# A change to a kernel

A Trainium2 kernel in Tile. Each change is traced through the code before it is run; then its result is given, and at the end why.

## The inputs

From the reference program:

~~~python
D_MODEL = 1024
BATCH = 1
SEQ = 2048
DEPTH = 1
D_MIX = D_MODEL
HEAD_DIM = 64
ATTN_WIDTH = D_MIX // 2
ATTN_HEADS = ATTN_WIDTH // HEAD_DIM
CONV_DIM = D_MIX - ATTN_WIDTH
CONV_GROUPS = 8
CONV_K = 3
D_FF = 2816
BLOCK_Q = 128
EPS = 1e-6
N_MOD = 6
IN_SPLITS = (ATTN_WIDTH, 2 * ATTN_WIDTH, 3 * ATTN_WIDTH, 3 * ATTN_WIDTH + ATTN_HEADS,
             3 * ATTN_WIDTH + ATTN_HEADS + CONV_DIM, 3 * ATTN_WIDTH + ATTN_HEADS + 2 * CONV_DIM)
D_IN = 3 * ATTN_WIDTH + ATTN_HEADS + 3 * CONV_DIM
kernel_name = "hymba_fox_shortconv_convffn_adaln"
_drawn_inputs = setup_inputs
def setup_inputs(seed: int = 0) -> dict:
    key = jax.random.key(seed)
    ks = jax.random.split(key, 16)
    f32 = jnp.float32
    nrm = lambda k, shape, std: jax.random.normal(k, shape, f32) * std
    return {
        "x": nrm(ks[0], (BATCH, SEQ, D_MODEL), 1.0),
        "c": nrm(ks[1], (BATCH, D_MODEL), 1.0),
        "w_ada": nrm(ks[2], (DEPTH, D_MODEL, N_MOD * D_MODEL), 0.5 * D_MODEL ** -0.5),
        "b_ada": nrm(ks[3], (DEPTH, N_MOD * D_MODEL), 0.02),
        "norm1_g": 1.0 + nrm(ks[4], (DEPTH, D_MODEL), 0.02),
        "w_in": nrm(ks[5], (DEPTH, D_MODEL, D_IN), D_MODEL ** -0.5),
        "b_forget": jax.random.uniform(ks[6], (DEPTH, ATTN_HEADS), f32, 1.0, 4.0),
        "q_norm_g": 1.0 + nrm(ks[7], (DEPTH, HEAD_DIM), 0.02),
        "k_norm_g": 1.0 + nrm(ks[8], (DEPTH, HEAD_DIM), 0.02),
        "conv_mix_w": nrm(ks[9], (DEPTH, CONV_K, CONV_DIM), CONV_K ** -0.5),
        "w_out": nrm(ks[10], (DEPTH, D_MIX, D_MODEL), D_MIX ** -0.5),
        "norm2_g": 1.0 + nrm(ks[11], (DEPTH, D_MODEL), 0.02),
        "w_up": nrm(ks[12], (DEPTH, D_MODEL, 2 * D_FF), D_MODEL ** -0.5),
        "ffn_conv_w": nrm(ks[13], (DEPTH, CONV_K, 2 * D_FF), CONV_K ** -0.5),
        "w_down": nrm(ks[14], (DEPTH, D_FF, D_MODEL), D_FF ** -0.5),
    }
def setup_inputs(seed=0):
    import zlib
    import numpy as np
    out = dict(_drawn_inputs(seed))
    spreads = {}
    factors = {'norm1_g': 6.038,
     'q_norm_g': 200.0,
     'k_norm_g': 200.0,
     'norm2_g': 63.172,
     'b_forget': 57.136}
    for name, (base, spread) in spreads.items():
        noise = np.random.default_rng([zlib.crc32(name.encode()), seed]).standard_normal(out[name].shape)
        drawn = base * np.exp(spread * noise) if base else spread * noise
        out[name] = __import__('jax').numpy.asarray(drawn.astype(out[name].dtype))
    for name, factor in factors.items():
        out[name] = (out[name] * factor).astype(out[name].dtype)
    return out
~~~

## The kernel

This version passes the check below. Parts that the changes do not touch are left out, as marked.

~~~python
from contextlib import ExitStack
from itertools import chain
import concourse.bass as bass
import concourse.tile as tile
from concourse import mybir
from concourse.masks import make_identity
from concourse._compat import with_exitstack
F32 = mybir.dt.float32
F32R = mybir.dt.float32r
F16 = mybir.dt.float16
BF16 = mybir.dt.bfloat16
I32 = mybir.dt.int32
AF = mybir.ActivationFunctionType
ALU = mybir.AluOpType
AX = mybir.AxisListType
PSUM = bass.MemoryType.PSUM
DRAM = bass.MemoryType.DRAM
P = 128
S = 2048
D = 1024
H = 8
DH = 64
AW = 512
CD = 512
DFF = 2816
NT = S // P
KD = D // P
NPAIR = DFF // P
EPS = 1e-6
# ... lines 30 to 36 left out
HS = 1.0
LINES = 528
NTEMP = 7
# ... lines 40 to 59 left out
):
    nc = tc.nc
    V, A, G, T = nc.vector, nc.scalar, nc.gpsimd, nc.tensor
    x, c, out = x[0], c[0:1], out[0]
    w_ada, b_ada, w_in, w_out, w_up, w_down = w_ada[0], b_ada[0:1], w_in[0], w_out[0], w_up[0], w_down[0]
    b_forget, ffn_conv_w, conv_mix_w = b_forget[0:1], ffn_conv_w[0], conv_mix_w[0]
    const = ctx.enter_context(tc.tile_pool(name="const", bufs=1))
    edge = ctx.enter_context(tc.tile_pool(name="edge", bufs=1, side="right"))
    edge.tile([P, 120], F32, name="edge")
    dram = ctx.enter_context(tc.tile_pool(name="dram", bufs=1, space=DRAM))
    q_hi = dram.tile([P, 4, S], F16, name="q_hi")
    q_lo = dram.tile([P, 4, S], F16, name="q_lo")
    k_hi = dram.tile([P, 4, S], F16, name="k_hi")
    k_lo = dram.tile([P, 4, S], F16, name="k_lo")
# ... lines 74 to 78 left out
    x1_sc = [dram.tile([P, D], F32, name=f"x1_sc{i}") for i in range(NT)]
    y_sc = [dram.tile([P, S], F32, name=f"y_sc{i}") for i in range(NPAIR)]
    ident = const.tile([P, P], F32, name="ident")
# ... lines 82 to 84 left out
    ones = const.tile([P, P], F32, name="ones")
# ... lines 86 to 88 left out
    G.affine_select(out=maskb, in_=maskb, pattern=[[-1, P]], compare_op=ALU.is_ge, fill=NEG, base=0, channel_multiplier=1)
# ... lines 90 to 94 left out
    a2 = const.tile([P, KD], F32, name="a2")
    sh2 = const.tile([P, KD], F32, name="sh2")
    cact = const.tile([P, KD], F32, name="cact")
    gq = const.tile([P, 2], F32, name="gq")
    qk = cst[:, 96:102]
    rg = cst[:, 104:112]
    gates = const.tile([P, 2 * D], F32, name="gates")
# ... lines 102 to 105 left out
    vmax = const.tile([P, NT], F32, name="vmax")
    vs = const.tile([P, 1], F32, name="vs")
    vi = const.tile([P, 1], F32, name="vi")
    def rsqrt_steps(pool, v, n, tag):
        b = pool.tile([P, 16], I32, tag=tag + "b", name=tag + "b")[:, 0:n]
        y = pool.tile([P, 16], F32, tag=tag + "y", name=tag + "y")[:, 0:n]
        t = pool.tile([P, 16], F32, tag=tag + "t", name=tag + "t")[:, 0:n]
        yield V.tensor_scalar(b, v.bitcast(I32), 1, None, op0=ALU.logical_shift_right)
        yield V.tensor_scalar(y.bitcast(I32), b, -1.0, 1597463007.0, op0=ALU.mult, op1=ALU.add)
        yield V.tensor_scalar(v, v, -0.5, None, op0=ALU.mult)
        for it in range(3):
            yield V.tensor_tensor(t, y, y, op=ALU.mult)
            yield V.tensor_tensor(t, t, v, op=ALU.mult)
            yield V.scalar_tensor_tensor(v if it == 2 else y, t, 1.5, y, op0=ALU.add, op1=ALU.mult)
    def rsqrt(*args):
        for _ in rsqrt_steps(*args):
            pass
    def pool_copy(dst, src):
        G.tensor_scalar(dst, src, 1.0, 0.0, op0=ALU.mult, op1=ALU.add)
    K = tc.keep_in_program_order
    def mm3(acc, ah, al, bh, bl, first, last, pin=True):
        for a, b, st, sp in ((ah, bh, first, False), (ah, bl, False, False), (al, bh, False, last)):
            ins = T.matmul(acc, lhsT=a, rhs=b, start=st, stop=sp)
            if pin:
                K(ins)
    st = ExitStack()
    end = ctx.enter_context(ExitStack())
    with ExitStack() as ph:
        hap = tc.tile_pool(name="ha", bufs=1, side="right")
        ha = hap.__enter__()
        wpool = ph.enter_context(tc.tile_pool(name="wpool", bufs=8))
        ps_t = ph.enter_context(tc.tile_pool(name="ps_t", bufs=2, space=PSUM))
        ps_m = ph.enter_context(tc.tile_pool(name="ps_m", bufs=6, space=PSUM))
# ... lines 139 to 146 left out
        def w_slice(src, shape):
            raw = wpool.tile(shape, F32, tag="wr", name="wr", bufs=4)
            nc.sync.dma_start(raw, src)
            return w_split(raw, shape)
        def w_split(raw, shape, eng=V):
            hi, lo = [
# ... lines 153 to 158 left out
        with ExitStack() as pa:
# ... lines 160 to 167 left out
            rows = lambda v: v.rearrange("a (r k) -> (a r) k", k=P)
# ... lines 169 to 172 left out
            def load_x(ch):
                for i in range(4 * ch, 4 * ch + 4):
                    x_t.append((wap_pool if ch == 1 else ap).tile([P, D], F32, tag="x", name="x_t", bufs=4))
# ... lines 176 to 189 left out
            def modulation(j, other=()):
# ... lines 191 to 198 left out
                raw = wap_pool.tile([P, LINES], F32, tag="wvr", name="wvr", bufs=4)[:, 0 : AW + H]
                nc.sync.dma_start(raw, w_in[j * P : (j + 1) * P, 2 * AW : 3 * AW + H])
                acc = [wap_pool.tile([P, 2 * P], F32, tag=f"mo{e}", name="acc", bufs=2) for e in range(2)]
# ... lines 202 to 219 left out
                K(A.activation(
                    a1[:, j : j + 1], pmod[:, 1:2], AF.Identity,
                    bias=bg[:, j : j + 1], scale=cst[:, 48 + j : 49 + j],
                ))
                wv.append(w_split(raw, [P, AW + H], V if j % 2 else G))
            def normalize(ch):
                ss = ap.tile([P, 16], F32, tag="ss", name="ss", bufs=2)[:, 0:4]
                for t in range(4):
                    i = ch * 4 + t
                    junk = ap.tile([P, D], BF16, tag="junk", name="junk")
# ... lines 230 to 242 left out
                hf32 = ap.tile([P, 512], F32, tag="hf", name="hf32", bufs=2)
# ... lines 244 to 257 left out
            early = [[ps_m.tile([P, 512], F32, tag="mm", name="pv") for _ in range(2)] for _ in range(3)]
# ... lines 259 to 283 left out
            for ch in range(4):
# ... lines 285 to 291 left out
                for t in range(4):
# ... lines 293 to 297 left out
                    else:
                        pv = [ps_m.tile([P, 512], F32, tag="mm", name="pv") for _ in range(2)]
                        for k in range(KD):
                            value_products(pv, ch, t, k)
                            first = {3: 1, 6: 2, 11: 3}
# ... lines 303 to 326 left out
        bp = ph.enter_context(tc.tile_pool(name="bp", bufs=2))
# ... lines 328 to 333 left out
        V.tensor_tensor(e_, e_, f2, op=ALU.max)
        A.activation(e_, e_, AF.Exp, scale=-1.0)
        V.tensor_scalar(s_, e_, 2.0, None, op0=ALU.add)
        V.reciprocal(s_, s_)
        V.tensor_tensor(s_, s_, e_, op=ALU.mult)
        V.tensor_tensor(e_, s_, s_, op=ALU.mult)
# ... lines 340 to 342 left out
        V.scalar_tensor_tensor(p_, p_, 1.0, s_, op0=ALU.add, op1=ALU.mult)
        V.tensor_scalar(e_, f2, 0.0, None, op0=ALU.min)
        V.scalar_tensor_tensor(f2, p_, -2.0, e_, op0=ALU.mult, op1=ALU.add)
        tri = bp.tile(n, F32, tag="p_", name="tri", bufs=1)
        G.affine_select(out=tri, in_=ones, pattern=[[1, P]], compare_op=ALU.is_ge, fill=0.0, base=0, channel_multiplier=-1)
# ... lines 348 to 360 left out
        def running_sum():
# ... lines 362 to 364 left out
        def running_offset():
# ... lines 366 to 372 left out
        gm = bp.tile([2, 2], F32, name="gm", bufs=1)
        def largest_gains():
# ... lines 375 to 378 left out
        def gain_scales():
# ... lines 380 to 392 left out
        def largest_value():
# ... lines 394 to 398 left out
        def value_scale():
# ... lines 400 to 407 left out
        def value_tile(i):
            vt = bp.tile([P, AW], F32, tag="tf", name="vt")
            nc.sync.dma_start(vt, v_sc[i * P : (i + 1) * P, :])
            def split():
                vo = bp.tile([P, H, P], F16, tag="th", name="vo")
                v3 = vt.rearrange("p (h d) -> p h d", d=DH)
                A.activation(vo[:, :, 0:DH], v3, AF.Copy, scale=vs)
                V.scalar_tensor_tensor(vo[:, :, DH:P], v3, vs, vo[:, :, 0:DH], op0=ALU.mult, op1=ALU.subtract)
                nc.sync.dma_start(
                    v16_sc[:, i * P : (i + 1) * P, :, :].rearrange("r p a d -> p r a d"),
                    vo.rearrange("p (r a) d -> p r a d", a=2),
                )
            return split
        splits = []
        def value_tiles(i):
            if splits:
# ... lines 424 to 430 stand in the diff
                for j in range(4):
                    K(T.transpose(
                        pt[:, j * P : (j + 1) * P], qn[:, 2 * j : 2 * j + 2, :].rearrange("p h d -> p (h d)"), ident
                    ))
                tf = bp.tile([P, 512], F32, tag="tf", name="tf")
                th = bp.tile([P, 512], F16, tag="th", name="th")
                tl = bp.tile([P, 512], F16, tag="tl", name="tl")
                A.activation(tf, pt, AF.Copy, scale=gain)
                pool_copy(th, tf)
                V.tensor_tensor(tl, tf, th, op=ALU.subtract)
                for dst, src in ((dst_hi, th), (dst_lo, tl)):
                    nc.sync.dma_start(dst[:, :, i * P : (i + 1) * P], src.rearrange("p (j n) -> p j n", j=4))
            normed = []
            for i in range(NT):
                ch, t = divmod(i, 4)
                acc = ps_m.tile([P, 512], F32, tag="mm", name="acc")
# ... lines 447 to 453 stand in the diff
                a3 = acc.rearrange("p (h d) -> p h d", d=DH)
                sq = bp.tile([P, 512], F32, tag="z", name="sq")
                A.activation(sq, acc, AF.Square)
                r = bp.tile([P, 16], F32, tag="r", name="r")[:, 0:H]
                V.tensor_reduce(r, sq.rearrange("p (h d) -> p h d", d=DH), axis=AX.X, op=ALU.add)
                V.tensor_scalar(r, r, 1.0 / DH, EPS, op0=ALU.mult, op1=ALU.add)
                rsqrt(bp, r, H, "rq")
                qn = bp.tile([P, H, DH], F32, tag="qn", name="qn")
                V.tensor_tensor(qn, a3, r.unsqueeze(2).broadcast_to([P, H, DH]), op=ALU.mult)
                normed.append((i, qn))
                if i in hooks:
# ... lines 465 to 471 stand in the diff
                    value_tiles(NT)
            return finish_last
        def modulate(m):
            col, q = ((3, 0), (4, 1), (2, 2), (5, 3))[m // 4][0] * D, m % 4
            acc = bp.tile([P, 256], F32, tag="mo", name="mo", bufs=2)
            for k in range(KD):
                wm = bp.tile([P, 256], F32, tag="wm", name="wm")
                nc.sync.dma_start(wm, w_ada[k * P : (k + 1) * P, col + q * 256 : col + (q + 1) * 256])
                if k == 0:
                    V.tensor_scalar(acc, wm, cact[:, 0:1], None, op0=ALU.mult)
                else:
                    V.scalar_tensor_tensor(acc, wm, cact[:, k : k + 1], acc, op0=ALU.mult, op1=ALU.add)
# ... lines 484 to 497 left out
            def rows():
# ... lines 499 to 504 left out
        def piece():
            if pieces:
                pieces.pop(0)()
            if taken[1] < 16:
                pieces.append(modulate(taken[1]))
# ... lines 510 to 513 left out
        def magnitudes():
            while up_tiles:
                n, t = up_tiles.pop(0)
                K(A.activation(t, t, AF.Abs, accum_out=l1[:, n : n + 1]))
                seen[0] = n + 1
# ... lines 519 to 525 stand in the diff
            t, u = [bp.tile([P, KD], F32, tag=n, name="abs", bufs=1) for n in ("p_", "s_")]
            for src, dst in ((a2, t), (sh2, u)):
                V.tensor_scalar(dst, src, -1.0, None, op0=ALU.mult)
                V.tensor_tensor(dst, dst, src, op=ALU.max)
            V.scalar_tensor_tensor(t, t, 32.0, u, op0=ALU.mult, op1=ALU.add)
            V.tensor_reduce(m[:, 0:1], t, axis=AX.X, op=ALU.max)
            V.tensor_reduce(m[:, 1:2], l1, axis=AX.X, op=ALU.max)
            yield
            pt = ps_t.tile([P, 512], F32, tag="tr", name="pt")
            K(T.transpose(pt[0:2, 0:P], m, ident))
            V.tensor_reduce(gm[:, 0:1], pt[0:2, 0:P], axis=AX.X, op=ALU.max)
            V.tensor_scalar(gm, ident[0:2, 0:2], gm[:, 0:1], None, op0=ALU.mult)
            yield
            pt = ps_t.tile([P, 512], F32, tag="tr", name="pt")
            K(T.matmul(pt[:, 0:2], lhsT=ones[0:2, :], rhs=gm, start=True, stop=True))
            r = rg[:, 0:2]
            V.tensor_scalar(r, pt[:, 0:2], 2.0**-40, 2.0**60, op0=ALU.max, op1=ALU.min)
            V.tensor_scalar(r.bitcast(I32), r.bitcast(I32), 0x7F800000, None, op0=ALU.bitwise_and)
            V.reciprocal(r, r)
            V.tensor_scalar(r.bitcast(I32), r.bitcast(I32), 0x7F800000, None, op0=ALU.bitwise_and)
            V.tensor_scalar(r, r, 4096.0, None, op0=ALU.mult)
            V.tensor_tensor(rg[:, 2:3], r[:, 0:1], r[:, 1:2], op=ALU.mult)
            V.reciprocal(rg[:, 3:4], rg[:, 2:3])
            V.tensor_scalar(a2, a2, r[:, 0:1], None, op0=ALU.mult)
# ... lines 550 to 557 stand in the diff
            tiles, steps = [], []
            load = lambda *a: steps.append(lambda: nc.sync.dma_start(*a))
            for tag, srcs in (("kh", (k_hi,)), ("qs", (q_hi, q_lo)), ("kl", (k_lo,))):
                t = sp.tile([P, S], F16, tag=tag, name=tag)
                for n, src in enumerate(srcs):
                    load(t[n * DH : (n + 1) * DH, :], src[r0:r1, pr, :])
                tiles.append(t)
            t = sp.tile([P, S], F32, tag="nf", name="nf")
            load(t, nf_sc[h].partition_broadcast(P))
            for k in (tiles[0], tiles[2]):
                steps.append(lambda k=k: K(G.tensor_scalar(k[DH:P, :], k[0:DH, :], 1.0, 0.0, op0=ALU.mult, op1=ALU.add)))
            return (*tiles, t), steps
        for j in range(4):
# ... lines 571 to 580 left out
            for ch in range(4):
                if j == 3 and ch == 2:
                    hap.__exit__(None, None, None)
                    sp = st.enter_context(tc.tile_pool(name="sp", bufs=2, side="right"))
                    head, steps = load_head(0)
                    for step in steps:
                        step()
                pr = {}
                for name in ("x", "c", "b"):
                    pr[name] = ps_m.tile([P, 512], F32, tag="mm", name="pr")
                    for k in range(KD):
                        wh, wl = w[name][k // 4]
                        mm3(pr[name], wh[:, k % 4, :], wl[:, k % 4, :], h_hi[k][ch], h_lo[k][ch], k == 0, k == KD - 1)
                        if (j, ch, k) == (0, 0, MID) and name in "xc":
                            last_q()
                    if j < 3:
                        magnitudes()
                z = bp.tile([P, LINES], F32, tag="z", name="z")[:, 0:514]
                if ch == 0:
                    G.memset(z[:, 0:2], 0.0)
                else:
                    G.tensor_copy(z[:, 0:2], zp[:, 512:514])
                A.activation(z[:, 2:514], pr["x"], AF.Copy)
                V.tensor_tensor(z[:, 2:514], z[:, 2:514], pr["c"], op=ALU.mult)
                zp = z
                if j or ch:
                    piece()
                if (j, ch) == (3, 0):
                    scales = up_scales()
                elif j == 3:
                    next(scales)
                bt = bp.tile([P, 512], F32, tag="qn", name="bt")
                A.activation(bt, pr["b"], AF.Copy)
                y = bp.tile([P, 512], F32, tag="tf", name="y")
                cw = [cst[:, 72 + 4 * m + j : 73 + 4 * m + j] for m in range(3)]
                G.tensor_scalar(y, z[:, 0:512], cw[0], None, op0=ALU.mult)
# ... lines 617 to 625 stand in the diff
        return (
            fq.tile([P, 1024], F32R, tag="hi", name="hi", bufs=4),
            fq.tile([P, 1024], F32R, tag="lo", name="lo", bufs=4),
# ... lines 629 to 705 stand in the diff
        ps_s = st.enter_context(tc.tile_pool(name="ps_s", bufs=4, space=PSUM, side="right"))
        ps_x = ph.enter_context(tc.tile_pool(name="ps_x", bufs=3, space=PSUM))
        ps_o = ph.enter_context(tc.tile_pool(name="ps_o", bufs=1, space=PSUM))
        def load_values(pr):
            v16 = cp.tile([P, NT, 2, P], F16, tag="v16", name="v16")
# ... lines 711 to 717 left out
        for h in range(H):
            for u in range(NT // 2):
                rows = [], []
# ... lines 721 to 727 left out
        def product(g):
            if len(products) > g:
                return
            while len(products) < min(g + GROUP, len(chunks)):
                h, u, _, i, c0, cw, last = chunks[len(products)]
# ... lines 733 to 741 left out
        def scores(un):
# ... lines 743 to 748 left out
            while taken[0] < len(chunks) and chunks[taken[0]][:2] == (un["h"], un["u"]):
                _, _, p, i, c0, cw, last = chunks[taken[0]]
# ... lines 751 to 765 left out
        def weights(un):
# ... lines 767 to 769 left out
            for p, (_, n, b0) in enumerate(un["parts"]):
                cols = s_t[:, b0 * P : (b0 + n) * P]
# ... lines 772 to 808 left out
        def values(un):
# ... lines 810 to 827 left out
            o = un["at"][:, NT - 1 - u : u - 1 if u else None : 2 * u + 1 - NT, (h % 2) * DH : (h % 2 + 1) * DH]
            K(V.tensor_tensor(o, po2, un["l"].unsqueeze(2).broadcast_to([P, 2, DH]), op=ALU.mult))
        def store(at, pr, chs):
            for ch in chs:
                pt = ps_x.tile([P, 512], F32, tag="x", name="pt")
                for t in range(4):
                    K(T.transpose(pt[:, t * P : (t + 1) * P], at[:, ch * 4 + t, :], ident))
                tm = cp.tile([P, 512], F32, tag="tm", name="tm", bufs=2)
                K(A.activation(tm, pt, AF.Copy, scale=vi))
                nc.sync.dma_start(m_at[pr][:, ch * 512 : (ch + 1) * 512], tm)
# ... lines 838 to 843 stand in the diff
            run = []
            if h < H:
                if u == 0:
                    steps = []
                    if h + 1 < H:
                        heads[h + 1], steps = load_head(h + 1)
                    if h % 2 == 0:
                        if h:
                            v16.append(load_values(h // 2))
                        at = cp.tile([P, NT, P], F32, tag="at", name="at")
                elif h + 1 < H:
                    steps[u - 1]()
                units.append({"h": h, "u": u, "at": at})
            for back, stage in ((1, weights), (0, scores), (2, turn), (4, values)):
                if 0 <= s - back < H * nu:
# ... lines 859 to 870 stand in the diff
                ps_d = end.enter_context(tc.tile_pool(name="ps_d", bufs=4, space=PSUM, side="right"))
            n = 0
            while run or n < 3:
                run = [g for g in run if next(g, 1) is None]
# ... lines 875 to 886 stand in the diff
    with ExitStack() as ph:
        fp = ph.enter_context(tc.tile_pool(name="fp", bufs=1))
        ps_u = ph.enter_context(tc.tile_pool(name="ps_u", bufs=3, space=PSUM))
        ps_n = ph.enter_context(tc.tile_pool(name="ps_n", bufs=1, space=PSUM))
        def temp():
            return fp.tile([P, 512], F32, tag="t2", name="t2", bufs=NTEMP)
# ... lines 893 to 944 stand in the diff
                        operand(name, k, columns(Q, 4 * n + k))
                        yield
                    continue
                b1 = columns(Q, k)
                yield
# ... lines 950 to 961 stand in the diff
        sub = lambda o, a, b: K(V.tensor_tensor(o, a, b, op=ALU.subtract))
        def high(raw, hi):
            K(A.activation(hi, raw, AF.Copy))
        def low(raw, hi, lo):
# ... lines 966 to 973 stand in the diff
                nc.sync.dma_start(
                    raw.rearrange("p (k n) -> p k n", n=P), w_up[:, ct * P : (ct + 1) * P].rearrange("(k p) n -> p k n", p=P)
                )
            (a11, a12), (a21, a22) = [[raw[:, 0:512], raw[:, 512:1024]] for raw in raws]
            pa, pb, pc, pd = [up_pair() for _ in range(4)]
            for raw in raws[::-1]:
                K(A.activation(raw, raw, AF.Copy, scale=rg[:, 1:2]))
            ops = [*halves(pa), *halves(pb), *halves(pc), halves(pd)[0]]
            s1 = temp()
            yield ops
            add(s1, a21, a22)
            sub(a21, a11, a21)
            yield
            high(raws[0], pa[0])
            yield
            low(raws[0], *pa)
            sub(a11, s1, a11)
            sub(a12, a12, a11)
            high(s1, ops[6][0])
            low(s1, *ops[6])
            yield
            high(raws[0], pb[0])
            yield
            low(raws[0], *pb)
            yield
            high(raws[1], pc[0])
            yield
            low(raws[1], *pc)
            yield
        ready = {}
        def first_weights():
            wts = up_weights(0)
            ready["ops"] = next(wts)
            ready["wts"] = wts
# ... lines 1008 to 1032 stand in the diff
                for k in range(4):
                    c = slice(k * P, (k + 1) * P)
                    bh, bl = bt[name, k]
                    for a, b, st, sp in (
                        (ah[:, c], bh, first and k == 0, False), (ah[:, c], bl, False, False), (al[:, c], bh, False, k == 3)
                    ):
                        K(T.matmul(acc, lhsT=a, rhs=b, start=st, stop=sp, skip_group_check=True))
            def keep_halo(u, ct):
                if hv == 0:
                    K(A.activation(halo[:, ct, :], u[:, 1024:1026], AF.Copy))
            def tap(u, ct):
                y = wide_temp()[:, 0:1024]
# ... lines 1045 to 1049 left out
            def finish(i, p1, Y, gate, val, yg):
# ... lines 1051 to 1053 left out
                yv = tap(val, NPAIR + i)
                keep_halo(val, NPAIR + i)
                K(A.activation(yg, yg, AF.Silu))
                taps(yv, val, NPAIR + i)
                yield
                K(V.tensor_tensor(yv, yg, yv, op=ALU.mult))
                nc.sync.dma_start(y_sc[i][:, hv * 1024 : (hv + 1) * 1024], yv)
                yield
            wts, ops = ready.pop("wts"), ready.pop("ops")
            last = None
# ... lines 1064 to 1070 stand in the diff
                if last:
# ... lines 1072 to 1078 stand in the diff
                if last:
                    next(last)
                gate, val = wide_temp(), wide_temp()
                for u, ct in ((gate, i), (val, NPAIR + i)):
                    K(A.activation(u[:, 0:2], halo[:, ct, :], AF.Copy))
                product(Y, os2, "t2", True)
                u2 = temp()
                add(u2, p1, Y)
                next(wts)
                if last:
                    next(last)
# ... lines 1090 to 1094 left out
                p5 = temp()
                K(A.activation(p5, Z, AF.Copy))
                product(Y, os3, "t3", False)
                u3 = temp()
                add(u3, p1, Y)
                add(val[:, 514:1026], u3, p5)
                product(Z, os4, "b22", False)
                next(wts)
                add(gate[:, 514:1026], u2, Z)
                yg = tap(gate, i)
                keep_halo(gate, i)
# ... lines 1106 to 1151 stand in the diff
def kernel(**inputs):
    import numpy as _np
    import concourse.bacc as _bacc
    import concourse.tile as _tile
    from concourse import mybir as _mybir
    from concourse.bass_utils import run_bass_kernel_spmd as _run
    nc = _bacc.Bacc("TRN2", target_bir_lowering=False, num_devices=1)
    arrays, args = {}, []
    for name in _INS:
        a = _np.ascontiguousarray(inputs[name])
        arrays[f"in_{name}_dram"] = a
        args.append(nc.dram_tensor(f"in_{name}_dram", a.shape, _mybir.dt.from_np(a.dtype), kind="ExternalInput").ap())
    for i, (shape, dtype) in enumerate(_OUTS):
        dt = _mybir.dt.from_np(_np.dtype(dtype))
        args.append(nc.dram_tensor(f"out_{i}_dram", shape, dt, kind="ExternalOutput").ap())
# ... lines 1167 to 1170 left out
~~~

## The check

Each version is built for the chip and then run in the instruction-level simulator with its race detector on. The run must end, and the outputs must be finite and agree with the reference within bounds. A version can fail by a data race, a semaphore race, a deadlock, NaN or inf, wrong values, a read of memory that it has not written, or a refusal by the build. The simulator fills memory that was never written with NaN and refuses most reads of bytes that still belong to an earlier tile. Tile gives a tile its slot at its first write; tiles of one tag take their slots in the order in which the code first writes them, while other ready work may be reordered; a deadlock over slots is found when the kernel is built.

## Change 1, to the kernel above

~~~diff
--- before.py
+++ after.py
@@ -424,7 +424,7 @@
                 splits.pop()()
             if i < NT:
                 splits.append(value_tile(i))
-        def project(col, gain, dst_hi, dst_lo, hooks):
+        def project(col, gain, dst_hi, dst_lo, hooks, lull):
             w = [w_slice(w_in[k * P : (k + 1) * P, col : col + AW], [P, AW]) for k in range(KD)]
             def finish(i, qn):
                 pt = ps_t.tile([P, 512], F32, tag="tr", name="pt")
@@ -447,7 +447,7 @@
                 for k in range(KD):
                     ah, al = h_hi[k][ch][:, t * P : (t + 1) * P], h_lo[k][ch][:, t * P : (t + 1) * P]
                     mm3(acc, ah, al, w[k][0], w[k][1], k == 0, k == KD - 1)
-                    if k == 3:
+                    if k == 3 and lull[0] <= i < lull[1]:
                         magnitudes()
                     if k == MID and len(normed) == 2:
                         finish(*normed.pop(0))
@@ -465,7 +465,8 @@
                     hooks[i]()
                 if col == 0:
                     value_tiles(i)
-                magnitudes()
+                if lull[0] <= i < lull[1]:
+                    magnitudes()
             def finish_last():
                 finish(*normed.pop(0))
                 if col == 0 and not normed:
@@ -519,7 +520,7 @@
             for n in range(seen[0], min(seen[0] + 1, 88)):
                 t = bp.tile([P, 512], F32, tag="wx", name="wx", bufs=1)
                 k, i = divmod(n, 11)
-                K(nc.scalar.dma_start(t, w_up[k * P : (k + 1) * P, i * 512 : (i + 1) * 512]))
+                K(nc.sync.dma_start(t, w_up[k * P : (k + 1) * P, i * 512 : (i + 1) * 512]))
                 up_tiles.append((n, t))
         def up_scales():
             m = bp.tile([P, 2], F32, name="m", bufs=1)
@@ -550,8 +551,8 @@
             V.tensor_scalar(sh2, sh2, r[:, 0:1], None, op0=ALU.mult)
             V.tensor_scalar(fcw, fcw, rg[:, 3:4], None, op0=ALU.mult)
             yield
-        last_k = project(AW, gq[:, 1:2], k_hi, k_lo, {0: largest_gains, 1: gain_scales, 3: running_sum, 5: running_offset, 7: largest_value, 9: value_scale})
-        last_q = project(0, gq[:, 0:1], q_hi, q_lo, {0: last_k, 1: last_k, 3: piece, 6: piece, 9: piece, 12: piece, 15: piece})
+        last_k = project(AW, gq[:, 1:2], k_hi, k_lo, {0: largest_gains, 1: gain_scales, 3: running_sum, 5: running_offset, 7: largest_value, 9: value_scale}, (0, 13))
+        last_q = project(0, gq[:, 0:1], q_hi, q_lo, {0: last_k, 1: last_k, 3: piece, 6: piece, 9: piece, 12: piece, 15: piece}, (2, 15))
         def load_head(h):
             pr, r0 = h // 2, (h % 2) * DH
             r1 = r0 + DH
@@ -617,9 +618,11 @@
                 V.scalar_tensor_tensor(y, z[:, 1:513], cw[1], y, op0=ALU.mult, op1=ALU.add)
                 V.scalar_tensor_tensor(y, z[:, 2:514], cw[2], y, op0=ALU.mult, op1=ALU.add)
                 V.tensor_tensor(y, y, bt, op=ALU.mult)
+                V.tensor_reduce(vmax[:, 4 * j + ch : 4 * j + ch + 1], y, axis=AX.X, op=ALU.max, apply_absolute_value=True)
                 nc.scalar.dma_start(m_cv[j][:, ch * 512 : (ch + 1) * 512], y)
     fb = end.enter_context(tc.tile_pool(name="fb", bufs=1))
-    fb.tile([P, 32], F32, name="rim")
+    rim = fb.tile([P, 32], F32, name="rim")
+    sums, om, osc, oinv = rim[:, 0:16], rim[:, 16:18], rim[:, 18:20], rim[:, 20:21]
     def raw_tile():
         return fq.tile([P, 1024], F32, tag="raw", name="raw", bufs=4)
     def pair_tiles():
@@ -629,77 +632,88 @@
         )
     def halves(tiles):
         return [[t[:, n * 512 : (n + 1) * 512] for t in tiles] for n in range(2)]
-    def split(raw, hi, lo):
-        A.activation(hi, raw, AF.Copy, scale=HS)
-        V.tensor_tensor(lo, raw, hi.bitcast(F32), op=ALU.subtract)
-        return hi, lo
     order = (4, 5, 6, 7, 0, 1, 2, 3)
-    wo, kept, src = {}, {}, {}
+    wo, kept, src, wp, mp = {}, {}, {}, {}, {}
     def load_out(n):
         hf, k = n // 8, order[n % 8]
         n0 = hf * 512
         wo[k, hf] = t = fb.tile([P, 512], F32, tag=f"wo{k}{hf}", name="wo")
         K(nc.sync.dma_start(t, w_out[k * P : (k + 1) * P, n0 : n0 + 512]))
-        return lambda: K(G.tensor_tensor(t, t, gates[:, n0 : n0 + 512], op=ALU.mult))
-    def load_mixed(Q, k):
-        cols = slice(Q * 512, (Q + 1) * 512)
+        if n == 0:
+            wo["junk"] = fb.tile([P, 1024], BF16, tag="src7", name="junk")
+        return (
+            lambda: K(G.tensor_tensor(t, t, gates[:, n0 : n0 + 512], op=ALU.mult)),
+            lambda: K(A.activation(wo["junk"][:, 0:512], t, AF.Abs, accum_out=sums[:, n : n + 1])),
+        )
+    def out_scales(pool):
+        K(V.tensor_reduce(om[:, 0:1], vmax, axis=AX.X, op=ALU.max))
+        K(V.scalar_tensor_tensor(om[:, 0:1], vi, 32768.0, om[:, 0:1], op0=ALU.mult, op1=ALU.max))
+        K(V.tensor_reduce(om[:, 1:2], sums, axis=AX.X, op=ALU.max))
+        yield
+        gm = rim[0:2, 22:24]
+        pt = pool.tile([P, 512], F32, tag="x", name="pt")
+        K(T.transpose(pt[0:2, 0:P], om, ident))
+        K(V.tensor_reduce(gm[:, 0:1], pt[0:2, 0:P], axis=AX.X, op=ALU.max))
+        K(V.tensor_scalar(gm, ident[0:2, 0:2], gm[:, 0:1], None, op0=ALU.mult))
+        yield
+        pt = pool.tile([P, 512], F32, tag="x", name="pt")
+        K(T.matmul(pt[:, 0:2], lhsT=ones[0:2, :], rhs=gm, start=True, stop=True))
+        bits = osc.bitcast(I32)
+        K(V.tensor_scalar(osc, pt[:, 0:2], 2.0**-40, 2.0**60, op0=ALU.max, op1=ALU.min))
+        K(V.tensor_scalar(bits, bits, 0x7F800000, None, op0=ALU.bitwise_and))
+        K(V.reciprocal(osc, osc))
+        K(V.tensor_scalar(bits, bits, 0x7F800000, None, op0=ALU.bitwise_and))
+        K(V.tensor_scalar(osc, osc, 16384.0, None, op0=ALU.mult))
+        K(V.tensor_tensor(oinv, osc[:, 0:1], osc[:, 1:2], op=ALU.mult))
+        K(V.reciprocal(oinv, oinv))
+        yield
+    def load_mixed(Q, i):
+        k, cols = order[i], slice(Q * 512, (Q + 1) * 512)
+        src[Q, k] = fb.tile([P, 512], F32, tag=f"src{i}", name="src")
         K(nc.sync.dma_start(src[Q, k], m_at[k][:, cols] if k < 4 else m_cv[k - 4][:, cols]))
-    def places(Q):
-        for i, k in enumerate(order):
-            if Q == 0:
-                src[Q, k] = fb.tile([P, 512], F32, tag=f"src{i}", name="src")
-            elif Q == 1:
-                src[Q, k] = fp.tile([P, 512], F32, tag=f"t{1 + i // 4}{i % 4}", name="src")
-            elif i % 2 == 0:
-                raw = raw_tile()
-                for j in range(2):
-                    src[Q, order[i + j]] = raw[:, j * 512 : (j + 1) * 512]
-    def mixed(Q, side=iter(()), at=()):
-        rows = [slice((Q * 4 + t) * P, (Q * 4 + t + 1) * P) for t in range(4)]
-        n = 0
-        if Q:
-            places(Q)
+    def scaled_pair(tile, raw, scale):
+        hi, lo = tile[:, 0:512], tile[:, 512:1024]
+        K(A.activation(hi, raw, AF.Copy, scale=scale))
+        K(V.scalar_tensor_tensor(lo, raw, scale, hi, op0=ALU.mult, op1=ALU.subtract))
+        return hi, lo
+    def prepare(Q, hf, i):
+        k = order[i]
         if Q == 0:
-            kept[0] = [raw_tile() for _ in range(4)]
-        elif Q == 1:
-            kept[1] = [wide_temp()[:, 0:D] for _ in range(4)]
-        for hf in range(2):
-            n0 = hf * 512
-            acc = [ps_d.tile([P, 512], F32, tag="d", name="acc") for _ in range(4)]
-            ops = []
-            for k in order:
-                if hf == 0 and (Q or k == 3):
-                    load_mixed(Q, k)
-                (mh, ml), (wh, wl) = halves(pair_tiles())
-                split(wo[k, hf], wh, wl)
-                split(src[Q, k], mh, ml)
-                ops.append((mh, ml, wh, wl))
-                for t in () if k == 2 else range(4):
-                    for o in ops:
-                        a, b = [m[:, t * P : (t + 1) * P] for m in o[:2]]
-                        mm3(acc[t], a, b, *o[2:], k == 4, o is ops[-1] and k == 3)
-                if k != 2:
-                    ops = []
-                n += 1
-                for _ in range(at.count(n)):
-                    next(side, None)
-                if Q < 2 and n == (2, 4)[Q]:
-                    for xp, r in zip(kept[Q], rows):
-                        K(nc.sync.dma_start(xp, x[r, :]))
-                if Q >= 2 and k == 0:
-                    kept[Q] = [temp() for _ in range(4)]
-                    for xp, r in zip(kept[Q], rows):
-                        K(nc.sync.dma_start(xp, x[r, n0 : n0 + 512]))
-                yield
-            for t in range(4):
-                xp = kept[Q][t]
-                if Q < 2:
-                    xp = xp[:, n0 : n0 + 512]
-                V.tensor_tensor(xp, acc[t], xp, op=ALU.add)
-                if Q >= 2:
-                    G.dma_start(x1_sc[Q * 4 + t][:, n0 : n0 + 512], xp)
-                elif hf:
-                    G.dma_start(x1_sc[Q * 4 + t], kept[Q][t])
+            if i % 2 == 0:
+                wp["two"] = fq.tile([P, 2048], F16, tag=("hi", "lo")[hf], name="wp", bufs=4)
+            n0 = i % 2 * 1024
+            wp[k, hf] = scaled_pair(wp["two"][:, n0 : n0 + 1024], wo[k, hf], osc[:, 1:2])
+        if hf == 0:
+            mp[Q, k] = scaled_pair(fb.tile([P, 1024], F16, tag=f"wo{k}{Q % 2}", name="mp"), src[Q, k], osc[:, 0:1])
+            if Q < 3:
+                load_mixed(Q + 1, i)
+    def mixed():
+        todo = [(Q, hf, i) for Q in range(4) for hf in range(2) for i in range(8)]
+        ready = 0
+        for n, (Q, hf, i) in enumerate(todo):
+            n0, k = hf * 512, order[i]
+            rows = [slice((Q * 4 + t) * P, (Q * 4 + t + 1) * P) for t in range(4)]
+            while ready < min(n + 3, 64):
+                prepare(*todo[ready])
+                ready += 1
+            if hf == 0 and i == 2:
+                kept[Q] = [wide_temp()[:, 0:D] if Q == 1 else raw_tile() for _ in range(4)]
+                for xp, r in zip(kept[Q], rows):
+                    K(nc.sync.dma_start(xp, x[r, :]))
+            if i == 0:
+                acc = [ps_d.tile([P, 512], F32, tag="d", name="acc") for _ in range(4)]
+            if i != 6:
+                for t in range(4):
+                    for e in (i,) if i < 7 else (6, 7):
+                        a, b = [m[:, t * P : (t + 1) * P] for m in mp[Q, order[e]]]
+                        mm3(acc[t], a, b, *wp[order[e], hf], e == 0, e == 7)
+            if i == 7:
+                for t in range(4):
+                    xp = kept[Q][t][:, n0 : n0 + 512]
+                    K(V.scalar_tensor_tensor(xp, acc[t], oinv, xp, op0=ALU.mult, op1=ALU.add))
+                    if hf:
+                        G.dma_start(x1_sc[Q * 4 + t], kept[Q][t])
+            yield
     with ExitStack() as ph:
         cs = ph.enter_context(tc.tile_pool(name="cs", bufs=6))
         cp = ph.enter_context(tc.tile_pool(name="cp", bufs=2))
@@ -838,6 +852,7 @@
                 yield
         units = []
         slow = []
+        gated = []
         nu = NT // 2
         for s in range(H * nu + 8):
             h, u = divmod(s, nu)
@@ -859,12 +874,12 @@
                     run.append(stage(units[s - back]))
             if s >= 16 and s % 16 in (0, 4):
                 slow.append(store(units[s - 5]["at"], (s - 16) // 16, (0, 3) if s % 16 == 0 else (1, 2)))
-            if s % 4 == 0 and s < H * nu:
-                gated = load_out(s // 4)
-            if s == (H - 1) * nu:
-                places(0)
+            if s % 2 == 0 and 28 <= s < 60:
+                gated.append(load_out((s - 28) // 2))
             if (H - 1) * nu <= s < H * nu - 1:
-                load_mixed(0, order[s - (H - 1) * nu])
+                load_mixed(0, s - (H - 1) * nu)
+            if s == 61:
+                slow.append(out_scales(ps_x))
             if s == H * nu:
                 st.close()
                 fq = end.enter_context(tc.tile_pool(name="fq", bufs=2, side="right"))
@@ -875,12 +890,15 @@
                 n += 1
                 if n == 3:
                     slow = [g for g in slow if next(g, 1) is None]
-            if s % 4 == 2 and s < H * nu:
-                gated()
+            if 28 <= s < 60 and s % 2:
+                gated[-1][0]()
+            if 30 <= s <= 60 and s % 2 == 0:
+                gated[(s - 30) // 2][1]()
             if s == H * nu:
-                first = mixed(0)
+                load_mixed(0, 7)
+                mix = mixed()
             if s >= H * nu:
-                next(first)
+                next(mix)
         for g in slow:
             for _ in g:
                 pass
@@ -893,52 +911,53 @@
         def wide_temp():
             return fp.tile([P, 1040], F32, tag="w4", name="w4", bufs=5)[:, 0:1026]
         def add_gated(acc, gate, src, dst):
-            xp = temp()
-            nc.sync.dma_start(xp, src)
             g = temp()
-            V.tensor_tensor(g, acc, gate, op=ALU.mult)
-            V.tensor_tensor(xp, xp, g, op=ALU.add)
-            nc.sync.dma_start(dst, xp)
+            K(V.tensor_tensor(g, acc, gate, op=ALU.mult))
+            K(V.tensor_tensor(src, src, g, op=ALU.add))
+            nc.sync.dma_start(dst, src)
         bt = {}
         def operand(name, k, raw):
             both = fp.tile([P, 1024], F16, tag=f"{name}{k}", name=name)
             bt[name, k] = hi, lo = both[:, 0:512], both[:, 512:1024]
-            A.activation(hi, raw, AF.Copy)
-            V.tensor_tensor(lo, raw, hi, op=ALU.subtract)
-        diff = lambda o, a, b: V.tensor_tensor(o, a, b, op=ALU.subtract)
+            K(A.activation(hi, raw, AF.Copy))
+            K(V.tensor_tensor(lo, raw, hi, op=ALU.subtract))
+        diff = lambda o, a, b: K(V.tensor_tensor(o, a, b, op=ALU.subtract))
         xn = {}
         def columns(Q, k):
             pt = ps_n.tile([P, 512], F32, tag="n", name="pt")
             for t in range(4):
                 K(T.transpose(pt[:, t * P : (t + 1) * P], xn[Q][t][:, k * P : (k + 1) * P], ident))
             h = temp()
-            A.activation(h, pt, AF.Identity, bias=sh2[:, k : k + 1], scale=a2[:, k : k + 1])
+            K(A.activation(h, pt, AF.Identity, bias=sh2[:, k : k + 1], scale=a2[:, k : k + 1]))
             return h
         def last_operands(Q, k):
             b21, t2 = bt["b21", k], bt["t2", k]
             t4 = temp()
             diff(t4, b21[0], t2[0])
             diff(t4, t4, t2[1])
-            V.tensor_tensor(t4, t4, b21[1], op=ALU.add)
+            K(V.tensor_tensor(t4, t4, b21[1], op=ALU.add))
             operand("t4", k, t4)
         def norm2(Q):
             if Q == 0:
                 fp.tile([P, 96], F32, name="rim2")
             ss = fp.tile([P, 16], F32, tag="ss", name="ss", bufs=2)[:, 0:4]
             xn[Q] = kept[Q] if Q < 2 else [wide_temp()[:, 0:D] for _ in range(4)]
+            if Q >= 2:
+                for t in range(4):
+                    K(nc.sync.dma_start(xn[Q][t], x1_sc[Q * 4 + t]))
+                yield
             for t in range(4):
-                if Q >= 2:
-                    nc.sync.dma_start(xn[Q][t], x1_sc[Q * 4 + t])
                 junk = fp.tile([P, D], BF16, tag="t2", name="junk", bufs=NTEMP)
-                A.activation(junk, xn[Q][t], AF.Square, accum_out=ss[:, t : t + 1])
-            V.tensor_scalar(ss, ss, 1.0 / D, EPS, op0=ALU.mult, op1=ALU.add)
-            rsqrt(fp, ss, 4, "r")
+                K(A.activation(junk, xn[Q][t], AF.Square, accum_out=ss[:, t : t + 1]))
+                if t % 2:
+                    yield
+            K(V.tensor_scalar(ss, ss, 1.0 / D, EPS, op0=ALU.mult, op1=ALU.add))
+            for ins in rsqrt_steps(fp, ss, 4, "r"):
+                K(ins)
             for t in range(4):
-                if Q < 2:
-                    G.tensor_scalar(xn[Q][t], xn[Q][t], ss[:, t : t + 1], 0.0, op0=ALU.mult, op1=ALU.add)
-                else:
-                    V.tensor_scalar(xn[Q][t], xn[Q][t], ss[:, t : t + 1], None, op0=ALU.mult)
-            yield
+                K(V.tensor_scalar(xn[Q][t], xn[Q][t], ss[:, t : t + 1], None, op0=ALU.mult))
+                if t % 2:
+                    yield
             for k in range(4):
                 if Q % 2 == 0:
                     for n, name in enumerate(("b11", "b21")):
@@ -950,12 +969,15 @@
                 b2, t3 = columns(Q, 4 + k), temp()
                 operand("b22", k, b2)
                 diff(t3, b2, b1)
+                yield
                 for e in bt["b11", k]:
                     diff(b1, b1, e)
                 operand("t1", k, b1)
+                yield
                 diff(b2, b2, b1)
                 operand("t2", k, b2)
                 operand("t3", k, t3)
+                yield
                 last_operands(Q, k)
                 yield
         add = lambda o, a, b: K(V.tensor_tensor(o, a, b, op=ALU.add))
@@ -966,8 +988,9 @@
             K(V.tensor_tensor(lo, raw, hi, op=ALU.subtract))
         used = [0]
         def up_pair():
+            n, j = divmod(used[0], 4)
             used[0] += 1
-            return [fb.tile([P, 1024], F16, tag=f"wo{order[(used[0] - 1) % 8]}{e}", name="pair") for e in range(2)]
+            return [fb.tile([P, 1024], F16, tag=f"wo{order[2 * j + e]}{n % 2}", name="pair") for e in range(2)]
         def up_weights(i):
             raws = [raw_tile() if i else fp.tile([P, 1024], F32, tag="first", name="raw", bufs=2) for _ in range(2)]
             for raw, ct in zip(raws, (i, NPAIR + i)):
@@ -1008,25 +1031,28 @@
             for _ in range(5):
                 next(wts)
                 yield
-        def first_pairs(Q):
-            raws = [load_pair(Q, 0, i) for i in range(3)]
-            yield
-            for i, raw in enumerate(raws):
-                ready[i] = split_pair(raw)
-                yield
-            while True:
-                yield
-        def load_pair(Q, hf, i):
+        def load_pair(n, i):
+            Q, hf = divmod(n, 2)
             raw = raw_tile()
-            nc.sync.dma_start(raw[:, 0:512], y_sc[i][:, Q * 512 : (Q + 1) * 512])
-            nc.sync.dma_start(raw[:, 512:1024], w_down[i * P : (i + 1) * P, hf * 512 : (hf + 1) * 512])
+            K(nc.sync.dma_start(raw[:, 0:512], y_sc[i][:, Q * 512 : (Q + 1) * 512]))
+            K(nc.sync.dma_start(raw[:, 512:1024], w_down[i * P : (i + 1) * P, hf * 512 : (hf + 1) * 512]))
             return raw
         def split_pair(raw):
             hi, lo = pair_tiles()
-            K(A.activation(hi, raw, AF.Copy, scale=HS))
+            K(A.activation(hi, raw, AF.Copy))
             K(V.tensor_tensor(lo, raw, hi.bitcast(F32), op=ALU.subtract))
             y, wd = halves((hi, lo))
             return (*y, *wd)
+        raws, pairs = {}, {}
+        def first_pairs(hv):
+            for i in range(3):
+                raws[4 * hv, i] = load_pair(4 * hv, i)
+            yield
+            for i in range(3):
+                pairs[4 * hv, i] = split_pair(raws.pop((4 * hv, i)))
+                yield
+            while True:
+                yield
         def up(hv):
             def product(acc, pair, name, first):
                 ah, al = pair
@@ -1064,7 +1090,7 @@
             for i in range(NPAIR):
                 o11, o12, os2, os4, os3, o22, os1 = ops
                 X, Y, Z = [
-                    (ps_d.tile([P, 512], F32, tag="d", name="acc") if i % 2 else ps_u.tile([P, 512], F32, tag="u", name="acc"))
+                    (ps_u.tile([P, 512], F32, tag="u", name="acc") if i % 2 else ps_d.tile([P, 512], F32, tag="d", name="acc"))
                     for _ in range(3)
                 ]
                 next(wts)
@@ -1072,7 +1098,7 @@
                     next(last)
                 next(wts)
                 product(X, o11, "b11", True)
-                wts = up_weights(i + 1) if i + 1 < NPAIR else first_pairs(2 * hv)
+                wts = up_weights(i + 1) if i + 1 < NPAIR else first_pairs(hv)
                 ops = next(wts)
                 p1 = temp()
                 K(A.activation(p1, X, AF.Copy))
@@ -1106,46 +1132,52 @@
                 next(wts)
                 product(Y, o22, "t4", False)
                 last = finish(i, p1, Y, gate, val, yg)
-            for _ in last:
+            return last
+        def down(hv, side):
+            todo = [(n, i) for n in range(4 * hv, 4 * hv + 4) for i in range(NPAIR)]
+            loaded = split = 3
+            for e, (n, i) in enumerate(todo):
+                Q, n0 = n // 2, n % 2 * 512
+                rows = [slice((Q * 4 + t) * P, (Q * 4 + t + 1) * P) for t in range(4)]
+                while split < min(e + 3, len(todo)):
+                    if loaded == split:
+                        raws[todo[loaded]] = load_pair(*todo[loaded])
+                        loaded += 1
+                    pairs[todo[split]] = split_pair(raws.pop(todo[split]))
+                    split += 1
+                while loaded < min(e + 6, len(todo)):
+                    raws[todo[loaded]] = load_pair(*todo[loaded])
+                    loaded += 1
+                if i == 0:
+                    acc = [ps_d.tile([P, 512], F32, tag="d", name="acc") for _ in range(4)]
+                if i == NPAIR - 3:
+                    xs = [fb.tile([P, 512], F32, tag=f"src{n % 2 * 4 + t}", name="xs") for t in range(4)]
+                    for xp, r in zip(xs, rows):
+                        K(nc.sync.dma_start(xp, x1_sc[r.start // P][:, n0 : n0 + 512]))
+                if i != NPAIR - 2:
+                    for t in range(4):
+                        c = slice(t * P, (t + 1) * P)
+                        for j in (i,) if i < NPAIR - 1 else (i - 1, i):
+                            yh, yl, wh, wl = pairs[n, j]
+                            mm3(acc[t], yh[:, c], yl[:, c], wh, wl, j == 0, j == NPAIR - 1)
+                if e < 3 or e % 2 == 0:
+                    next(side, None)
+                if i == NPAIR - 1:
+                    for t in range(4):
+                        add_gated(acc[t], gates[:, D + n0 : D + n0 + 512], xs[t], out[rows[t], n0 : n0 + 512])
+            for _ in side:
                 pass
-        def down(Q, hf, side=iter(())):
-            n0 = hf * 512
-            acc = [ps_d.tile([P, 512], F32, tag="d", name="acc") for _ in range(4)]
-            w = [ready.pop(i, None) for i in range(NPAIR)]
-            order = [(i, t) for i in range(NPAIR - 2) for t in range(4)]
-            order += [(i, t) for t in range(4) for i in range(NPAIR - 2, NPAIR)]
-            for i, t in order:
-                if w[i] is None:
-                    w[i] = split_pair(load_pair(Q, hf, i))
-                if t == 0 and i >= NPAIR - 8:
-                    next(side, None)
-                yh, yl, wh, wl = w[i]
-                c = slice(t * P, (t + 1) * P)
-                mm3(acc[t], yh[:, c], yl[:, c], wh, wl, i == 0, i == NPAIR - 1, False)
-            for t in range(4):
-                r = Q * 4 + t
-                add_gated(
-                    acc[t], gates[:, D + n0 : D + n0 + 512], x1_sc[r][:, n0 : n0 + 512], out[r * P : (r + 1) * P, n0 : n0 + 512]
-                )
-        for _ in first:
-            pass
-        for _ in mixed(1, norm2(0), (1, *range(5, 13))):
-            pass
-        steps = chain(norm2(1), first_weights())
-        for _ in mixed(2, steps, (1, 4, 7, 10, 13, 16)):
-            pass
-        for _ in mixed(3, steps, (2, 5, 8, 12, 13, 14, 15, 15, 16)):
+        steps = {Q: norm2(Q) for Q in range(4)}
+        weights = first_weights()
+        early = chain(steps[0], (None for _ in range(4)), steps[1], weights)
+        for n, _ in enumerate(mix, 8):
+            if n >= 17:
+                next(early, None)
+        for _ in early:
             pass
         for hv in range(2):
-            up(hv)
-            for n in range(4):
-                steps = first_weights() if hv == 0 and n == 3 else iter(())
-                down(2 * hv + n // 2, n % 2, steps)
-                for _ in steps:
-                    pass
-                if hv == 0 and n < 2:
-                    for _ in norm2(2 + n):
-                        pass
+            last = up(hv)
+            down(hv, last if hv else chain(last, steps[2], steps[3], first_weights()))
 _INS = ["x", "c", "w_ada", "b_ada", "norm1_g", "w_in", "b_forget", "q_norm_g", "k_norm_g", "conv_mix_w", "w_out",
         "norm2_g", "w_up", "ffn_conv_w", "w_down"]
 _OUTS = [((1, 2048, 1024), "float32")]
~~~

### Trace

1. The hunks, in order.
- `project` gains `lull`; `magnitudes()` is called only inside a window of `i`; the `wx` load moves to `nc.sync`.
- The conv loop writes the abs-max of `y` into `vmax[:, 4*j+ch]`.
- `rim` becomes `sums`, `om`, `osc`, `oinv`, `gm`.
- `load_out` gains an Abs with `accum_out=sums`, and a junk tile under tag `src7`.
- New `out_scales` (PSUM `ps_x`), `scaled_pair` and `prepare`; rewritten `load_mixed`, and one `mixed` generator with F16 pairs under tags `hi`, `lo`, `wo{k}{Q%2}`.
- The attention loop moves `load_out` to s = 28..58 and starts `out_scales` at s = 61.
- `add_gated`, `norm2`, `up_pair`, `first_pairs`, `up`, `down` are pinned, resliced and retagged; new driver.

2. Do all 88 columns of `l1` get written before `up_scales`? Each `magnitudes()` call processes the pending tile and loads one more, since `seen[0] = n + 1` and the load range is one long. So c calls process c − 1 tiles, and 89 calls are needed.
- Before: each `project` made 16 × 2 = 32 calls, giving 64. The conv loop calls it for j < 3: 3 × 4 chunks × 3 names = 36. The total was 100, capped by `min(..., 88)`.
- After: window (0, 13) has 13 values of i, 26 calls. Window (2, 15) also has 13, 26 calls. 52 + 36 = 88 calls.

3. The count by hand. Call 1: `up_tiles` is empty, n = 0 is loaded. Call 2: processes 0, `seen` = 1, loads 1. Call 45: processes 43, loads 44. Call 88: processes 86, `seen` = 87, loads 87. No printed call follows: `if j < 3: magnitudes()` is the last site. Tile 87 is loaded and its `A.activation(..., accum_out=l1[:, 87:88])` is never issued.

4. The count is one short of the constant 88, so the sites are listed again. The printed ones are `k == 3` and the end of the i loop in `project`, and the conv loop. The diff shows `def up_scales():` followed by `m = bp.tile(...)`, and the next printed line is `t, u = [...]`. Lines 519 to 525 are the four lines of the load loop, `def up_scales`, `m = ...`, and one more line that neither the listing nor the diff context prints: 519 `for n`, 520 `t =`, 521 `k, i =`, 522 the DMA, 523 `append`, 524 `def up_scales`, 525 `m =`. That accounts for all seven, so no line is hidden there and `up_scales` holds no draining call. Lines 510 to 513, the hooks and lines 571 to 580 (head of the j loop) are left out.

5. The reader. `V.tensor_reduce(m[:, 1:2], l1, axis=AX.X, op=ALU.max)` runs at the first `next(scales)`, at (j, ch) = (3, 1), over all of `l1`. The allocation of `l1` is left out. `divmod(n, 11)` over 8 k-tiles gives 8 × 11 = 88 tiles, matching 88 columns. On the printed lines column 87 has no writer, so this read meets bytes never written. If they hold NaN, the value goes through `m`, the transpose, `gm`, `rg[:, 0:2]`, then `a2`, `sh2` and `fcw`; whether the max operations keep a NaN, the Trainium skill does not say.

6. `vmax` reuse: is the value scale disturbed? `largest_value` is hooked at i = 7 of the k projection, ahead of the conv loop in program order, so the new write is a tracked write-after-read. Columns 4j + ch cover 0..15 = NT, all rewritten before `out_scales`.

7. `sums`: `load_out(n)` runs at s = 28 + 2n, the gating at s = 29 + 2n through `gated[-1][0]`, the Abs at s = 30 + 2n through `gated[(s-30)//2][1]`. For n = 15 that is 58, 59, 60. `out_scales` is appended at s = 61 and steps once per s: 61, 62, 63. `osc` and `oinv` are traced at s = 63, ahead of the first `prepare` at s = 64. All 16 columns are written, and `gm = rim[0:2, 22:24]` overlaps none of the other slices.

8. Tag `src7`: junk is last written at s = 60 and `load_mixed(0, 7)` comes after the loop body at s = 64, so the single slot is free. `order[7]` = 3 needs `m_at[3]`. Its stores start at s = 64 (chunks 0, 3) and s = 68; the `slow` step at n == 3 traces chunk 0 before `load_mixed(0, 7)`. `load_mixed(1, 7)` is in `prepare(0,0,7)` at n = 5, s = 69. Is chunk 1 stored by then? It is the first step of the store appended at s = 68, so yes. Chunk 2 is traced at s = 69, long before `load_mixed(2, 7)`.

9. Slot order in `prepare`: for hf = 0, `wp` reads `wo[k,0]` and then `mp[0,k]` takes tag `wo{k}0`, after that last read. `mp[1,k]` takes `wo{k}1` at todo 16 and later, after `wp[k,1]` at todo 8..15. `mp[2,k]` is prepared two entries ahead, from n = 30, when `mp[0,*]` finished at n = 15. `wp` uses 4 `hi` and 4 `lo` slots of 4096 bytes, the same size as the F32R pairs.

10. `raw` slots: `kept[0]` holds all four from n = 2. `kept[2]` asks at n = 34. `norm2(0)` has 1 + 1 + 2 + 8 = 12 yields, stepped from n = 17 to 28, so `kept[0]` is finished. `kept[3]` at n = 50 follows the stores at n = 47. `norm2(1)` starts at n = 33, after `kept[1]` completes at n = 31.

11. F16 range: `osc[:, 1]` scales the largest row sum to below 2 × 16384 = 32768. `osc[:, 0]` does the same for max(`vmax`, 32768 × `vi`); the bound behind 32768 lies in `value_scale`, which is left out. Both are powers of two and `oinv` undoes their product. In `scalar_tensor_tensor(xp, acc[t], oinv, xp, ...)` only `acc` is in PSUM, which is legal.

12. `down`: pairs e, e+1, e+2 are live, plus e−1 at i = 21, which makes 4 = `bufs`. Raw loads run to e+5 with splits to e+2, so 3 are live, and `norm2` and the first weights use other tags. `y_sc[21]` is stored by `last`, drained at e = 0, 1, 2 and following even steps, ahead of `load_pair(n, 21)` at e = 16. `side` has about 46 steps inside the loop and `for _ in side` drains the rest.

13. Weighing. Steps 6 to 12 close on printed lines. The fault of steps 2 to 5 is the same on every schedule: 88 calls process 87 tiles, and the reduce over `l1` reads a column with no printed writer. It comes before attention and before all the other changed code. The forecast is a read of unwritten memory, with NaN downstream second. A pass remains possible through the unprinted allocation of `l1` or an unprinted call site.

Verdict before the run: it reads memory that it has not written, or goes out of bounds (chance of passing: 36 in 100).

### Result

The version read memory that it had not written, or went out of bounds.

~~~text
RuntimeError: Attempt to read data for sbuf tensor l1_1838 (id: 247) accessed memory that's potentially conflicting with
  - sm3_200 (line 165, id: 60)
~~~

## Trying a fix

Steps 2 to 5 hold the fault. The tensor `l1_1838` (id 247) is their `l1`: its unwritten column 87 still belongs to the earlier `sm3_200` (id 60, line 165). One draining `magnitudes()` at the head of `up_scales` supplies the missing write and keeps both windows.

~~~diff
--- before.py
+++ after.py
@@ -524,4 +524,5 @@
                 up_tiles.append((n, t))
         def up_scales():
+            magnitudes()
             m = bp.tile([P, 2], F32, name="m", bufs=1)
             t, u = [bp.tile([P, KD], F32, tag=n, name="abs", bufs=1) for n in ("p_", "s_")]
~~~

The added call is the 89th: it takes the Abs of tile 87 into `l1[:, 87:88]`, then `range(88, 88)` loads nothing more. It runs at (3, 1), before the reduce over `l1` in the same generator, and needs no new space. `sums` and `vmax` already have all 16 columns written. The remaining risk is a second fault in the rewritten `mixed`, `up` or `down`, which this run never reached; the slot counts of `mixed` and `down` agree with steps 9 to 12. Chance of passing: 80 in 100.

The patched version passed the check.

The pass confirms that the missing call was the fault. The added `magnitudes()` is call 89 and cures it, keeping both windows; the change's other hunks passed only together, and the patched version was not run on a chip. The message names no column, but the Abs that the added call issues writes column 87 alone, so the pass points to that column. "already have all 16 columns written" is false at (3, 1): `sums` and the last new `vmax` columns come later, before `out_scales`. A wider window is another place.

## Why change 1 failed

The rule comes from the code: each `magnitudes()` call drains the pending tile and loads one more, so 88 tiles need 89 calls, all ahead of the reduce over `l1`. Before the change the same reduce and `if j < 3` were protected by 32 + 32 + 36 = 100 calls. A chip would read stale bytes into the max that sets the weight scale `rg[:, 1:2]`; whether outputs suffer depends on those bytes (not run).

The trace in hindsight. Steps 2 and 3 decided it, and they hold. Step 5 names the right reader, but its "bytes never written" does not fit the message, which gives the bytes to the earlier tile `sm3_200`. Three sentences elsewhere are false. Step 4 first speaks of one line that is printed nowhere; the load loop has five lines, not four, and the step's own list then accounts for all seven. Step 13 says that the reduce over `l1` comes before all the other changed code, yet the new `vmax` writes of j < 3 and of (3, 0) are traced before it. Step 13 also says that steps 6 to 12 close on printed lines, which steps 6 and 11 do not. The runs settle step 13's two doubts: no unprinted call site adds the missing call, and the unprinted allocation of `l1` does not fill it. The NaN path of step 5 was never reached, since the read was refused first. Steps 4, 5 and 11 rested on left-out lines, and step 6 on the unprinted body of `largest_value`. The trace named no second fault, and the patched version passed with the code of steps 6 to 12 unchanged.

To carry over. When a change narrows the call sites of a helper that loads one tile per call and processes it on the next, count the calls: N tiles need N + 1, all traced before the instruction that reads the whole accumulator tile.
